# A change to a kernel

A Trainium2 kernel in Tile. Each change is traced through the code before it is run; then its result is given, and at the end why.

## The inputs

From the reference program:

~~~python
D_MODEL = 1024
BATCH = 1
SEQ = 512
DEPTH = 1
CTX_LEN = 256
GRID_W = 64
EPS = 1e-6
HG_HEADS = 4
HG_DK = 128
HG_DV = 128
HG_KDIM = HG_HEADS * HG_DK
HG_WIDTH = HG_HEADS * HG_DV
CHUNK = 32
HY_WIDTH = 512
HY_SHORT = 3
HY_EMB = 33
HY_FILTER_HIDDEN = 64
HY_FILTER_SCALE = 0.05
HY_DECAY_TARGET = 1e-2
HY_FAST_PCT = 0.3
HY_SLOW_PCT = 1.5
SPLIT_POINTS = (HG_KDIM, 2 * HG_KDIM, 3 * HG_KDIM, 3 * HG_KDIM + HG_WIDTH,
                3 * HG_KDIM + 2 * HG_WIDTH, 3 * HG_KDIM + 2 * HG_WIDTH + 3 * HY_WIDTH)
IN_WIDTH = 3 * HG_KDIM + 2 * HG_WIDTH + 3 * HY_WIDTH + 2 * D_MODEL
N_GROUPS = 4
EXPERTS_PER_GROUP = 8
TOP_K = 2
D_EXPERT = 512
kernel_name = "hybrid_hgrn2_hyena_hmoe_dit_block"
F32 = jnp.float32
~~~

## The kernel

This version passes the check below. Parts that the changes do not touch are left out, as marked.

~~~python
import math
from contextlib import ExitStack
import concourse.bass as bass
import concourse.tile as tile
from concourse import mybir
from concourse.bass import ds
from concourse._compat import with_exitstack
F32 = mybir.dt.float32
F32R = mybir.dt.float32r
BF = mybir.dt.bfloat16
I32 = mybir.dt.int32
AF = mybir.ActivationFunctionType
OP = mybir.AluOpType
AX = mybir.AxisListType
P = 128
T = 512
NT = 4
TC = 256
D = 1024
KD = 8
H = 4
EPS = 1e-6
NE = 32
CAP = 64
NEXTRA = 15
NA = 19
NB = 23
NJ = 14
NU = 3
N8 = 10
FIX = 4
W1 = 8
# ... lines 33 to 35 left out
ORD = (5, 3, 2, 7, 6, 0, 4, 1)
LEAD = 2
BIG = 16
LAG = 4
ADA = 2
NV = 5
NW = 12
LK = (4, 2)
PN = ()
K0 = 12
K1 = 0
PLAN = (26, 28, 36, 38, 44, 54, 57, 62, 76, 80, 84, 94, 112)
TWO_PI_HI = 6.28125
TWO_PI_LO = 2.0 * math.pi - 6.28125
MAGIC = 12582912.0
C_ID, C_MF, C_MD, C_ONE, C_TRI, C_TOK, C_WT, C_I32, C_HALF, C_N = 0, 128, 256, 288, 416, 544, 548, 580, 612, 614
@with_exitstack
def kernel_body(ctx: ExitStack, tc: tile.TileContext, a, out, dbg=None):
    nc = tc.nc
    V, G = nc.vector, nc.gpsimd
    dbg = dbg or {}
    PSUM = bass.MemoryType.PSUM
    NOSYNC = mybir.DependencyInfo(mybir.DependencyClass.NoSync, mybir.DependencyReason.DATA)
    def dump(name, tile_ap, idx=None):
        if name in dbg:
            dst = dbg[name] if idx is None else dbg[name][idx]
            nc.sync.dma_start(dst, tile_ap)
    const = ctx.enter_context(tc.tile_pool(name="const", bufs=1))
    dram = ctx.enter_context(tc.tile_pool(name="dram", bufs=1, space=bass.MemoryType.DRAM))
    pp = ctx.enter_context(tc.tile_pool(name="pp", bufs=1, space=PSUM))
    base = ctx.enter_context(tc.tile_pool(name="base", bufs=1))
    mid = ctx.enter_context(tc.tile_pool(name="mid", bufs=1))
    front = ExitStack()
    fp = front.enter_context(tc.tile_pool(name="front", bufs=1))
    def ps_mm(shape=(P, 512)):
        return pp.tile(list(shape), F32, name="ps_mm", tag="mm", bufs=4)
    def ps_t(shape=(P, 512)):
        return pp.tile(list(shape), F32, name="ps_t", tag="t", bufs=4)
    def th(name, shape=(P, 512), dt=F32):
        return fp.tile(list(shape), dt, name=name, tag="h", bufs=NB)
    def tj(name, shape=(P, 512), dt=F32):
        return fp.tile(list(shape), dt, name=name, tag="j", bufs=NJ)
    def ts(name, shape=(P, 512), dt=F32):
        return fp.tile(list(shape), dt, name=name, tag="s", bufs=3)
    def ta(name, shape=(P, 2, 512), dt=F32):
        return mid.tile(list(shape), dt, name=name, tag="a", bufs=NA)
    def unit(name, shape, dt=F32):
        return base.tile(list(shape), dt, name=name, tag="w8", bufs=NU)
    gate, users = [None], []
    def act(o, i, f, **kw):
        r = nc.scalar.activation(o, i, f, **kw)
        if f not in (AF.Copy, AF.Identity, AF.Square):
            users.append(r)
            if gate[0] is not None:
                tc.add_manual_dep(r.ins, gate[0].ins.name, NOSYNC, reason="activation table")
        return r
    def act_set(name):
        p = nc.scalar.preload_act_table_set(name)
        for r in users:
            tc.add_manual_dep(p.ins, r.ins.name, NOSYNC, reason="activation table")
        users.clear()
        gate[0] = p
    EXPLN, SIGM, SILU = "natural_log_exp_and_others", "sigmoid_and_others", "silu_and_others"
    def mm(o, l, r, start=True, stop=True):
        nc.tensor.matmul(o, l, r, start=start, stop=stop)
    def mm3(o, l, r, start, stop):
        mm(o, l[1], r[0], start, False)
        mm(o, l[0], r[1], False, False)
        mm(o, l[0], r[0], False, stop)
    def split(view, shape):
        hi = fp.tile(list(shape), F32R, name="wh", tag="wh", bufs=2)
        lo = fp.tile(list(shape), F32R, name="wl", tag="wl", bufs=2)
        act(hi, view, AF.Copy)
        V.tensor_sub(lo, view, hi)
        return hi, lo
    def later(r):
        return tc.keep_in_program_order(r)
    cst = const.tile([P, C_N], F32, name="cst")
# ... lines 114 to 118 left out
    cT = const.tile([P, 2, KD], F32, name="cT")
# ... lines 120 to 128 left out
    eps_t = const.tile([P, 1], F32, name="eps_t")
# ... lines 130 to 146 left out
    zero = const.tile([P, 512], BF, name="zero")
    V.memset(zero, 0.0)
    def warm(n):
        p = ps_t()
        for i in range(n):
            mm(p, zero[:, 0:P], zero)
    V.tensor_copy(fw[0:33, 0, 64:P], fw[0:33, 0, 0:64])
    V.tensor_copy(fw[0:64, 1, 64:P], fw[0:64, 1, 0:64])
    pf = const.tile([P, 4], F32, name="pf")
    prm = const.tile([P, P], F32, name="prm", tag="prm")
    def cw(w, n):
        return prm[:, w * 12 + n:w * 12 + n + 1]
    def cb(n):
        return prm[:, 36 + n:37 + n]
    def hyd(n):
        return prm[:, 48 + n:49 + n]
    ng = prm[:, 68:69]
    xs_d = dram.tile([T, D], F32, name="xs_d")
    mrow_d = dram.tile([4, D], F32, name="mrow_d")
    ada_v = a["ada_w"][0].rearrange("(p k) n -> p k n", k=KD)
    w_in_v = a["w_in"][0].rearrange("(k p) n -> p k n", p=P)
    def columns2(c0, c1):
        w = unit("wi", (P, 2, KD, P))
        nc.sync.dma_start(w[:, 0], w_in_v[:, :, c0:c0 + P])
        nc.sync.dma_start(w[:, 1], w_in_v[:, :, c1:c1 + P])
        return w[:, 0], w[:, 1]
    def columns(c0):
        w = unit("wi", (P, KD, 256))
        nc.sync.dma_start(w, w_in_v[:, :, c0:c0 + 256])
        return w[:, :, 0:P], w[:, :, P:2 * P]
# ... lines 177 to 188 left out
    for k in range(KD):
        if k == NU:
            for m in range(4):
                nc.sync.dma_start(tabf[m], a["k_tabf"][:, m])
        aws.append(unit("aw", (P, 2048)))
        nc.sync.dma_start(aws[k], ada_v[:, k, 0:2048])
    firsts = columns2(2560, 3072)
    pada = ps_mm()
    def ada_row(k):
        for j in range(4):
            mm(pada[32 * j:32 * j + 32], ccs[:, k, :], aws[k][:, j * 512:(j + 1) * 512], k == 0, k == KD - 1)
    order = ExitStack()
    order.enter_context(tc.manual_schedule(engines={mybir.EngineType.PE, mybir.EngineType.DVE}))
    warm(W1)
    pz = ps_t()
    mm(pz, fw[0:33, 0], zT[0:33])
# ... lines 205 to 208 left out
    ccs = const.tile([P, KD, 32], F32, name="ccs")
    V.memset(ccs, 0.0)
    act_set(SILU)
    for j in range(2):
        act(ccs[:, :, j], cT[:, j, :], AF.Silu)
    def sin_layer(ps, b, f, nm):
        x = tj(nm + "a")
        V.tensor_scalar(x, ps, pf[:, b:b + 1], pf[:, f:f + 1], op0=OP.add, op1=OP.mult)
        n = tj(nm + "n")
        V.tensor_scalar(n, x, 1.0 / (2.0 * math.pi), MAGIC, op0=OP.mult, op1=OP.add)
        V.tensor_scalar(n, n, MAGIC, None, op0=OP.subtract)
        V.scalar_tensor_tensor(x, n, -TWO_PI_HI, x, op0=OP.mult, op1=OP.add)
        V.scalar_tensor_tensor(x, n, -TWO_PI_LO, x, op0=OP.mult, op1=OP.add)
        V.tensor_scalar(x, x, 3.1415925, -3.1415925, op0=OP.min, op1=OP.max)
        s = tj(nm + "s")
        act(s, x, AF.Sin)
        return s
# ... lines 226 to 233 left out
    h2f = sin_layer(pz, 2, 3, "f2")
    warm(W3)
    act_set(EXPLN)
    def rstd_of(x, nm, junk, n=D):
        ss = const.tile([P, 1], F32, name=nm + "s", tag="st", bufs=8)
        act(junk, x, AF.Square, accum_out=ss)
        act(ss, ss, AF.Ln, scale=1.0 / n, bias=eps_t)
        r = const.tile([P, 1], F32, name=nm + "r", tag="st", bufs=8)
        act(r, ss, AF.Exp, scale=-0.5)
        return r
    hp, hm, xn = [], [], []
    def filters(m):
        for j, (dst, nm) in enumerate(((hp, "hp"), (hm, "hm"))):
            ph = ps_t()
            mm(ph, h2f[:, m * P:(m + 1) * P], w3[:, j])
            x = tj(f"{nm}{m}")
            V.tensor_mul(x, ph, dec[m])
            dst.append(x)
    def normed(i):
        r = rstd_of(xts[i], "x", th("junk", (P, D), BF))
        xn.append(ta("xn", (P, D)))
        V.tensor_scalar(xn[i], xts[i], r, None, op0=OP.mult)
    def dft_steps(b, srcs_c, srcs_s, new, r, hold=False):
        for cs, src in ((0, srcs_c), (2, srcs_s)):
            p2 = []
            for par in range(2):
                p = ps_mm() if hold and cs and not par else ps_t()
                for aa in range(2):
                    mm(p, tabf[cs + par][:, aa, b * P:(b + 1) * P], src[par * 2 + aa], aa == 0, aa == 1)
                p2.append(p)
                if par == 0:
# ... lines 265 to 277 left out
    def dft(b, srcs_c, srcs_s, new):
        r = []
        for _ in dft_steps(b, srcs_c, srcs_s, new, r):
            pass
        return r
    def new_a():
        t = ta("spec")
        return t[:, 0], t[:, 1]
# ... lines 286 to 313 left out
    VLO = (0, 2, 4, 6)
    def turned(k, pool):
        p = pool()
        for i in range(NT):
            nc.tensor.transpose(p[:, i * P:(i + 1) * P], xn[i][:, k * P:(k + 1) * P], ident)
        return p
# ... lines 320 to 328 left out
    gc = const.tile([P, 2, KD], F32, name="gc", tag="gc")
    sc = const.tile([P, 2, KD], F32, name="sc")
    def by_k(x):
        return x.rearrange("p (j k) -> p k j", k=4)
    def shift_scale(j):
        V.tensor_add(by_k(sc[:, j]), pc[:, :, 0, :, j], by_k(prm[:, 81:89]))
        V.tensor_add(by_k(gc[:, j]), pc[:, :, 1, :, j], by_k(prm[:, 89:97]))
        V.scalar_tensor_tensor(gc[:, j], gc[:, j], 1.0, prm[:, 73:81], op0=OP.add, op1=OP.mult)
# ... lines 337 to 340 left out
    ws = [[fp.tile([P, KD, P], F32R, name=n, tag=n, bufs=2) for n in ("wh", "wl")] for w in firsts]
    pair = [ps_mm() for w in ws]
    def high(j):
        act(ws[j][0], firsts[j], AF.Copy)
    def low(j, eng):
        eng.tensor_sub(ws[j][1], firsts[j], ws[j][0])
    def partial(j, k):
        hi, lo = ws[j]
        mm3(pair[j], (hi[:, k], lo[:, k]), (hT[k][:, 0], hT[k][:, 1]), k == 0, k == KD - 1)
    raw = []
    def ready(k):
        if k + 5 < KD:
            pre.append(turned(k + 5, (ps_t, ps_mm, ps_t)[k]))
        raw.append(ts("hraw"))
        g, s = gc[:, 0, k:k + 1], sc[:, 0, k:k + 1]
        V.tensor_scalar(raw[k], pre[k], g, s, op0=OP.mult, op1=OP.add)
        hT.append(ta("hT", dt=F32R))
        act(hT[k][:, 0], pre[k], AF.Identity, scale=g, bias=s)
    def rest(k):
        (V if k in VLO else G).tensor_sub(hT[k][:, 1], raw[k], hT[k][:, 0])
# ... lines 361 to 380 left out
    def parts_of(w):
        return split(w, (P, KD, P))
    def times_x(w):
        p = ps_mm()
        for k in range(KD):
            mm3(p, (w[0][:, k], w[1][:, k]), (hT[k][:, 0], hT[k][:, 1]), k == 0, k == KD - 1)
        return p
    def times_ctx(w):
        q = ps_mm((P, TC))
        for k in range(KD):
            mm3(q, (w[0][:, k], w[1][:, k]), (hcT[k // 2][:, k % 2, 0], hcT[k // 2][:, k % 2, 1]), k == 0, k == KD - 1)
        return q
    def proj(w):
        return times_x(parts_of(w))
    def conv3(u, p, n):
        act(u, p, AF.Identity, scale=cw(1, n), bias=cb(n))
        V.scalar_tensor_tensor(u[:, 1:T], p[:, 0:T - 1], cw(0, n), u[:, 1:T], op0=OP.mult, op1=OP.add)
        V.scalar_tensor_tensor(u[:, 0:T - 1], p[:, 1:T], cw(2, n), u[:, 0:T - 1], op0=OP.mult, op1=OP.add)
# ... lines 399 to 423 left out
    def weights():
        for j in range(1, 4):
            yield from columns2(2560 + P * j, 3072 + P * j)
        for j in range(0, 4, 2):
            yield from columns(3584 + P * j)
        for h in range(4):
            yield from columns2(512 + P * h, 1024 + P * h)
            yield from columns2(1536 + P * h, P * h)
        for c in range(2):
            yield from columns(2048 + 256 * c)
# ... lines 434 to 438 left out
    def evac(n, p):
        if n < 8:
            j = n // 2
            if n % 2 == 0:
                conv3(u[j], p, j)
            else:
                x1 = tj("x1")
                conv3(x1, p, 4 + j)
                G.tensor_mul(u[j], u[j], x1)
        else:
            conv3(x0[n - 8], p, n)
    wsrc = weights()
    seq = [parts_of(next(wsrc))]
    evac(0, pair[0])
    ncx = norm_ctx()
    last = pair[1]
    def advance(n):
        nonlocal last
        p = times_x(seq.pop(0))
        seq.append(parts_of(next(wsrc)))
        evac(n - 1, last)
        last = p
# ... lines 461 to 465 left out
    last = times_x(seq.pop(0))
    seq.append(parts_of(next(wsrc)))
    ut = []
    for m in range(4):
# ... lines 470 to 479 left out
    Y = []
# ... lines 481 to 503 left out
    def new_j():
        return tj("dx"), tj("dy")
    seq.append(parts_of(next(wsrc)))
    r0 = dft(0, ut, ut, new_j)
    y0 = product(0, r0)
    evac(8, last)
    next(y0)
    last = times_x(seq.pop(0))
    seq.append(parts_of(next(wsrc)))
    next(y0)
    r1 = dft(1, ut, ut, new_j)
# ... lines 515 to 517 left out
    last = times_x(seq.pop(0))
    seq.append(parts_of(next(wsrc)))
    next(y1)
    evac(10, last)
    last = times_x(seq.pop(0))
    seq.append(parts_of(next(wsrc)))
    next(y1)
    next(y1)
    evac(11, last)
    Z, ZC, VB, VC, Q, S = {}, {}, {}, {}, {}, {}
    def gate_of(h, d, w):
        p, q = times_x(w), times_ctx(w)
        if d == 0:
            ZC[h] = tj("zc", (P, 2, TC))
        Z[d, h] = tj("z")
        act(Z[d, h], p, AF.Copy)
        V.tensor_copy(ZC[h][:, d], q)
    gate_of(0, 0, seq.pop(0))
    yb = []
    for j in range(4):
# ... lines 538 to 553 left out
        yb.append((hl[:, 0], hl[:, 1]))
    seq.append(parts_of(next(wsrc)))
    gate_of(0, 1, seq.pop(0))
    order.close()
    order.enter_context(tc.manual_schedule(engines={mybir.EngineType.PE}))
    seq.append(parts_of(next(wsrc)))
    lbc = const.tile([P, 3, 8], F32, name="lbc")
    mx = const.tile([P, 8], F32, name="lbm")
    V.tensor_max(mx, prm[:, 52:60], prm[:, 60:68])
    e01 = const.tile([P, 2, 8], F32, name="lbe")
# ... lines 564 to 570 left out
    def lb(d, h):
        return lbc[:, 0, d * 4 + h:d * 4 + h + 1]
    def oml(d, h):
        return lbc[:, 1, d * 4 + h:d * 4 + h + 1]
    smask = fp.tile([P, T + 32], F32, name="smask")
# ... lines 576 to 578 left out
    def steps_x(w, p):
        for k in range(KD):
            mm3(p, (w[0][:, k], w[1][:, k]), (hT[k][:, 0], hT[k][:, 1]), k == 0, k == KD - 1)
            yield 2
    def steps_ctx(w, q):
        for k in range(KD):
            mm3(q, (w[0][:, k], w[1][:, k]), (hcT[k // 2][:, k % 2, 0], hcT[k // 2][:, k % 2, 1]), k == 0, k == KD - 1)
            yield 1
    def following():
        seq.extend(parts_of(w) for w in [next(wsrc, None)] if w is not None)
    def value_query(h):
        w, p, q = seq.pop(0), ps_mm(), ps_mm((P, TC))
# ... lines 591 to 616 left out
    def gate_steps(h, d):
        w, p, q = seq.pop(0), ps_mm(), ps_mm((P, TC))
        yield from steps_x(w, p)
        Z[d, h] = tj("z")
        act(Z[d, h], p, AF.Copy)
        yield from steps_ctx(w, q)
        following()
        if d == 0:
            ZC[h] = tj("zc", (P, 2, TC))
        V.tensor_copy(ZC[h][:, d], q)
    gr = []
    def readout_gates():
        for n in range(4):
            w, p = seq.pop(0), ps_mm()
            yield from steps_x(w, p)
            following()
            x = tj("g")
            act(x, p, AF.Copy)
            gr.append(x)
    def sig_head(h):
        act_set(SIGM)
        sgc = th("sgc", (P, 2, TC))
        act(sgc, ZC[h], AF.Sigmoid)
        act(ZC[h], ZC[h], AF.Sigmoid, scale=-1.0)
        sg = []
        for d in range(2):
            sg.append(th("sg"))
            act(sg[d], Z[d, h], AF.Sigmoid)
            act(Z[d, h], Z[d, h], AF.Sigmoid, scale=-1.0)
        act_set(EXPLN)
        for d in range(2):
            act(sgc[:, d], sgc[:, d], AF.Ln, scale=oml(d, h), bias=lb(d, h))
            act(sg[d], sg[d], AF.Ln, scale=oml(d, h), bias=lb(d, h))
        return sgc, sg
    at = fp.tile([P, 4, P], F32, name="at", tag="at")
    atd = fp.tile([P, 4, 32], F32, name="atd")
# ... lines 653 to 681 left out
    def r4(x):
        return x.rearrange("p (b l c) -> p b l c", l=4, c=32)
    def r16(x):
        return x.rearrange("p (j c) -> p j c", c=32)
    def gla(d, h, lf):
# ... lines 687 to 699 left out
        E = const.tile([P, 4, 4], F32, name="E", tag="E", bufs=2)
# ... lines 701 to 711 left out
        F = const.tile([P, 4, 16], F32, name="F", tag="F", bufs=2)
# ... lines 713 to 732 left out
        KU = th("KU")
# ... lines 734 to 825 left out
    def readout(h):
        ot, sq = late.pop(0)
        act(sq, sq, AF.Ln, bias=eps_t)
        act(sq, sq, AF.Exp, scale=-0.5)
        V.tensor_mul(ot, ot, sq)
        O[h] = ot
    O, late = {}, []
    def fill(h):
        yield from value_query(h)
        if h < 3:
            for d in range(2):
                yield from gate_steps(h + 1, d)
        else:
            yield from readout_gates()
    PLACES = PLAN
    at_, pos = [], 0
    for h in range(4):
# ... lines 843 to 847 left out
        for cost in fill(h):
            pos += cost
            while at_ and at_[0][0] <= pos:
                _, hh, c = at_.pop(0)
                next(c, None)
                if late:
                    readout(hh)
    while at_:
        _, hh, c = at_.pop(0)
        next(c, None)
    if late:
# ... lines 859 to 861 left out
    def branch_cols(j, c0):
        w = unit("wp", (P, 4, 512))
        nc.sync.dma_start(w, wp_v[j][:, :, c0:c0 + 512])
        return [w[:, :, i * P:(i + 1) * P] for i in range(4)]
    def times_y(w, y):
        p = ps_mm()
        for k in range(4):
            mm3(p, (w[0][:, k], w[1][:, k]), y[k], k == 0, k == 3)
        return p
    ada = dict(n=0, loads=[], full=[])
    def ada_load():
        n = ada["n"]
        ada["n"] += 1
        if n < 2 * KD:
            c0 = 2048 + 2048 * (n // KD)
            ws = [th("ada") for j in range(4)]
            for j in range(4):
                nc.sync.dma_start(ws[j], ada_v[:, n % KD, c0 + j * 512:c0 + (j + 1) * 512])
            ada["loads"].append((n, ws))
    def ada_step():
        n, ws = ada["loads"].pop(0)
        half, k = divmod(n, KD)
        if k == 0:
            ada["acc"] = [th("acc") for j in range(4)]
        for w, acc in zip(ws, ada["acc"]):
            if k == 0:
                V.tensor_scalar(acc, w, ccs[:, k, 0:1], None, op0=OP.mult)
            else:
                V.scalar_tensor_tensor(acc, w, ccs[:, k, 0:1], acc, op0=OP.mult, op1=OP.add)
        if k == KD - 1:
            ada["full"].append((ada["acc"], half))
        ada_load()
    def ada_end():
        if not ada["full"]:
            return
        acc, half = ada["full"].pop(0)
        c0 = 2048 + 2048 * half
        brow = th("brow")
        G.memset(brow, 0.0)
# ... lines 901 to 905 left out
        V.scalar_tensor_tensor(mr, p, float(P), brow, op0=OP.mult, op1=OP.add)
        nc.scalar.dma_start(mrow_d.rearrange("m (j n) -> (m j) n", n=512)[4 * half:4 * half + 4], mr[0:128:32])
    def halves(hi, lo, w):
        act(hi, w, AF.Copy)
        V.tensor_sub(lo, w, hi)
        return hi, lo
    def gates():
        wg, wb = {}, {}
        def gate_cols(j, n):
            if j < 2:
                wg[j, n] = columns((5120, 4096)[j] + n * P)
        gate_cols(0, 0)
        for j in range(2):
            wb[j, 0] = branch_cols(1 - j, 0)
            for n in range(8):
# ... lines 921 to 930 left out
                if n == 3:
                    wb[j, 4] = branch_cols(1 - j, 4 * P)
    act_set(SIGM)
    order.enter_context(tc.manual_schedule(engines={mybir.EngineType.PE, mybir.EngineType.DVE}))
    for i in range(ADA):
# ... lines 936 to 938 left out
    def advance(f, y=None):
        p = f(seq.pop(0)) if y is None else f(seq.pop(0), y)
        seq.extend(w for w in [next(gsrc, None)] if w is not None)
        return p
    ya, gb = [], []
# ... lines 944 to 964 left out
    def out_raw(kk, hf):
        w = unit("wo", (P, 4, 512))
        nc.sync.dma_start(w, w_out_v[:, 4 * kk:4 * kk + 4, hf * 512:(hf + 1) * 512])
        return w
    def row(m, tile_):
        nc.gpsimd.dma_start(tile_, mrow_d[m:m + 1, :].to_broadcast([P, D]))
# ... lines 971 to 974 left out
    c0 = const.tile([P, 36], F32, name="c0")
    nc.sync.dma_start(c0[:, 0:4], a["moe_router_g_b"].to_broadcast([P, 4]))
    nc.sync.dma_start(c0[:, 4:36], a["moe_router_e_b"].rearrange("o g e -> o (g e)").to_broadcast([P, 32]))
    L = const.tile([P, NT, 36], F32, name="L")
    ss = const.tile([P, 2, NT], F32, name="ss")
    mk = const.tile([P, 3, KD], F32, name="mk")
    mp = const.tile([P, 3, KD], F32, name="mp")
# ... lines 982 to 988 left out
        for hf in range(2):
# ... lines 990 to 1008 left out
    def mixed(n):
        hl = ta("mix", dt=F32R)
        act(hl[:, 0], es[n], AF.Copy)
        V.tensor_sub(hl[:, 1], es[n], hl[:, 0])
        mix.append((hl[:, 0], hl[:, 1]))
# ... lines 1014 to 1033 left out
    mixed(7)
    act_set(EXPLN)
    raw1 = [out_raw(kk, 1) for kk in range(2)]
    xacc = []
# ... lines 1038 to 1056 left out
    def steps(g, n=KD):
        for i in range(n):
            next(g)
# ... lines 1060 to 1078 left out
    def next_wo1():
        k = len(wo1)
        if k < 6:
            hl = tj("woh", dt=F32R), tj("wol", dt=F32R)
        else:
            hl = fp.tile([P, 2, 512], F32R, name="wo", tag=("wh", "wl")[k - 6], bufs=2)
            hl = hl[:, 0], hl[:, 1]
        w = raw1[k // 4][:, k % 4]
        G.tensor_mul(w, w, gt1[1])
        wo1.append(halves(*hl, w))
    def beside(o, r):
        steps(o, 4)
        next(r)
        steps(o, 2)
        next(r)
        steps(o, 2)
# ... lines 1095 to 1099 left out
    V.tensor_scalar(ss[:, 0], ss[:, 0], 1.0 / D, EPS, op0=OP.mult, op1=OP.add)
    wsrc = [a["moe_w_gate"][0].rearrange("g j (p k) f -> (g j) p k f", k=8),
            a["moe_w_up"][0].rearrange("g j (p k) f -> (g j) p k f", k=8),
            a["moe_w_down"][0].rearrange("g j (p k) d -> (g j) p k d", k=4)]
    def fetch_a(u, e, half):
        w = [ta("ew", (P, 2, 512)) for i in range(2)]
        for i in range(2):
            nc.sync.dma_start(w[i], wsrc[u][e][:, 4 * half + 2 * i:4 * half + 2 * i + 2])
        return [w[i // 2][:, i % 2] for i in range(4)]
    AA = const.tile([P, 2, NT, NE], BF, name="AA", tag="prm")
    A, A1 = AA[:, 0], AA[:, 1]
    gm3 = const.tile([P, 3, NT], F32, name="gm3", tag="gc")
    gm, m12 = gm3[:, 0], gm3[:, 1:3]
    rs = fp.tile([P, 512], F32, name="rs", tag="at")
# ... lines 1114 to 1149 left out
    def finish(i):
        yield from router(i, 1)
        r = const.tile([P, 1], F32, name="r2", tag="st", bufs=8)
# ... lines 1153 to 1180 left out
    next(f[1])
    for n in range(KD - LEAD):
        steps(g[2], 1)
        steps(g[3], 1)
        if n < 2:
            next(f[1])
        if n == 2:
            for _ in ro[0]:
                next(ro[1], None)
            next(f[0])
            next(f[1])
    steps(g[3], LEAD - 1)
    next(f[2])
    steps(g[3], 1)
    next(f[2])
    next(f[2])
    next(f[3])
    steps(ro[2], R2)
    next(f[3])
    next(f[3])
    for _ in ro[3]:
        next(ro[2], None)
    warm(W4)
    pq = ps_t((P, NT + 1, NE))
    mm(pq, zero[:, 0:P], zero[:, 0:(NT + 1) * NE], True, False)
    mm(pq[:, 0:NT], tri_b, A, False, False)
    for i in range(NT):
        mm(pq[:, i + 1:], one_b, A[:, i:i + 1].to_broadcast([P, NT - i, NE]), False, i == NT - 1)
    dump("L", L)
    front.close()
    stream = ctx.enter_context(tc.tile_pool(name="stream", bufs=1, reuse_waits="tile"))
    post = ctx.enter_context(tc.tile_pool(name="post", bufs=1, reuse_waits="tile"))
    def pt_(name, shape, tag=None, bufs=1, dt=F32):
        return post.tile(list(shape), dt, name=name, tag=tag or name, bufs=bufs)
    def unit2(name, shape, n):
        if n < NV:
            return stream.tile(list(shape), F32, name=name, tag="va", bufs=NV)
        return post.tile(list(shape), F32, name=name, tag="vb", bufs=N8 - NV)
    gt2 = ta("gt2", (P, D))
    iota = pt_("iota", (P, T))
    G.iota(iota, pattern=[[1, T]], base=1, channel_multiplier=0, allow_small_or_imprecise_dtypes=True)
    next(f[2])
    next(f[3])
    row(3, gt2)
    i32 = cst[:, C_I32:C_I32 + 32]
    def rt(name, shape, dt=F32):
        return pt_(name, [P] + list(shape), dt=dt)
    def one_hot(pl, n, apart=False):
        oh = pt_("oh", (P, NT, 4, CAP), "oh", 1, F32R)
        for i, k in [(i, 1) for i in range(NT)] if apart else [(0, NT)]:
            V.tensor_tensor(oh[:, i:i + k, 0:n], iota[:, None, None, 0:CAP].to_broadcast([P, k, n, CAP]),
                            pl[:, i:i + k, :, None].to_broadcast([P, k, n, CAP]), op=OP.is_equal)
        return oh
    place = rt("place", (NT, NE))
    V.scalar_tensor_tensor(place, pq[:, 0:NT], 1.0, A, op0=OP.add, op1=OP.mult)
    oh0 = one_hot(place[:, :, 0:4], 4, True)
    order.close()
    cnt = rt("cnt", (NE,))
    V.tensor_copy(cnt, pq[:, NT])
    eg = rt("eg", (NT, 4))
    V.tensor_tensor(eg, L[:, :, 0:4], gm[:, :, None].to_broadcast([P, NT, 4]), op=OP.subtract)
    act(eg, eg, AF.Exp)
    ptop = rt("ptop", (NT,))
    V.tensor_reduce(ptop, eg, axis=AX.X, op=OP.add)
    V.reciprocal(ptop, ptop)
    W = rt("W", (2, NT))
    V.tensor_sub(W[:, 1], m12[:, 1], m12[:, 0])
    act(W[:, 1], W[:, 1], AF.Exp)
    V.tensor_scalar(W[:, 0], W[:, 1], 1.0, None, op0=OP.add)
    V.reciprocal(W[:, 0], W[:, 0])
    V.tensor_mul(W[:, 0], W[:, 0], ptop)
    V.tensor_mul(W[:, 1], W[:, 0], W[:, 1])
    aux = rt("aux", (NT, NE, 2))
    V.tensor_copy(aux[:, :, :, 0], cst[:, C_TOK:C_TOK + 4][:, :, None].to_broadcast([P, NT, NE]))
    t1 = pt_("t1", [P, NT, NE], "r32", 2)
    V.tensor_tensor(t1, A1, W[:, 0][:, :, None].to_broadcast([P, NT, NE]), op=OP.mult)
    t2 = pt_("t2", [P, NT, NE], "r32", 2)
    V.tensor_tensor(t2, A, A1, op=OP.subtract)
    V.tensor_tensor(t2, t2, W[:, 1][:, :, None].to_broadcast([P, NT, NE]), op=OP.mult)
    V.tensor_add(aux[:, :, :, 1], t1, t2)
    act_set(SILU)
    ring = [0]
    swap = {}
    def expert(s):
        if s < FIX:
            return s
        if s not in swap:
            swap[s] = nc.values_load(ids[0:1, s:s + 1], engines=[mybir.EngineType.SP], min_val=0, max_val=NE - 1)
        return swap[s]
    def fetch(u, e, half):
        k = 4 if u < 2 else 2
        n = ring[0] % (NU + N8)
        ring[0] += 1
        w = unit("ew", (P, k, 2048 // k)) if n < NU else unit2("ew", (P, k, 2048 // k), n - NU)
        ks = slice(k * half, k * half + k)
        if isinstance(e, int):
            nc.sync.dma_start(w, wsrc[u][e][:, ks])
        else:
            nc.sync.dma_start(w, wsrc[u][ds(e, 1)].rearrange("o p k f -> (o p) k f")[:, ks])
        return [w[:, i] for i in range(k)]
    def load2(u, j):
        r = [[], []]
        for half in range(2):
            for hh in range(2):
                r[hh] += early[hh] if u == 1 and half == 1 and j == 0 else fetch(u, expert(2 * j + hh), half)
        return r
    def slot_info(oh, sel, auxs):
        p = ps_t((P, 2))
        for hh in range(2):
            for i in range(NT):
                mm(p[64 * hh:64 * hh + 64], oh[:, i, sel[hh]].bitcast(F32), auxs[hh][:, i, :], i == 0, i == NT - 1)
        si = pt_("si", (P, 4), "si", 4)
        V.tensor_copy(si[:, 0:2], p)
        return si
    def spread(si, half=None):
        o = pt_("ohw", (P, T), "ohw", 2, F32R)
        if half is None:
            V.tensor_scalar(o, iota, si[:, 0:1], None, op0=OP.is_equal)
        else:
            V.tensor_scalar(o, iota, si[:, 0:1], half, op0=OP.is_equal, op1=OP.mult)
        return o
    def gather(oh, n, xg, ks):
        for k in range(*ks, 2):
            p = ps_t((P, 2, 4, CAP))
            for j in range(2):
                for i in range(NT):
                    for part in (1, 0):
                        mm(p[:, j, 0:n], hh2[i][part][:, k + j::8], oh[:, i, 0:n], i == 0 and part == 1,
                           i == NT - 1 and part == 0)
            for j in range(2):
                g, s = (mp[:, m, k + j:k + j + 1] for m in (1, 0))
                for m in range(0, n, 2):
                    w = min(2, n - m)
                    o = xg[m // 2][:, k + j, 0:w * CAP].rearrange("p (a b) -> p a b", b=CAP)
                    if m == 0:
                        act(o, p[:, j, m:m + w], AF.Identity, scale=g, bias=s)
                    else:
                        V.tensor_scalar(o, p[:, j, m:m + w], g, s, op0=OP.mult, op1=OP.add)
    def infos(oh, q):
        return [slot_info(oh, (2 * m, 2 * m + 1), [aux[:, :, 4 * q + 2 * m + hh] for hh in range(2)])
                for m in range(2)]
    def prepare(q):
        oh = one_hot(place[:, :, 4 * q:4 * q + 4], 4)
        xg = [ta("xg", (P, KD, P)) for m in range(2)]
        gather(oh, 4, xg, (0, KD))
        return list(zip(xg, infos(oh, q)))
    def hidden(j, xg, more=None, xe=None):
        gu, ge = [], []
        for u in range(2):
            w = load2(u, j)
            p = ps_mm()
            for k in range(KD):
                if k == 4 and more is not None:
                    more()
                    more = None
                for hh in range(2):
                    mm(p[64 * hh:64 * hh + 64], xg[:, k, 64 * hh:64 * hh + 64], w[hh][k], k == 0, k == KD - 1)
            gu.append(p)
            if xe is not None:
                ge.append(one_mm(xe, w[0]))
        hd = pt_("hd", (P, 512), "hid", 1)
        act(hd, gu[0], AF.Silu)
        V.tensor_mul(hd, hd, gu[1])
        return hd if xe is None else (hd, one_hidden(ge))
    def turn(hd):
        p = ps_t((P, 4, P))
        for k in range(4):
            nc.tensor.transpose(p[:, k], hd[:, k::4], ident)
        hT = pt_("hT", (P, 4, P), "hT", 1)
        act(hT, p, AF.Copy)
        return hT
    def parts(yf, n):
        yh, yl = ta("yh", dt=F32R), ta("yl", dt=F32R)
        for hf in range(n):
            act(yh[:, hf], yf[:, hf], AF.Copy)
            G.tensor_sub(yl[:, hf], yf[:, hf], yh[:, hf])
        return yh, yl
    def down(j, hT, si, he=None, sie=None):
        w = load2(2, j)
        py = [ps_mm() for hf in range(2)]
        for k in range(4):
            for hf in range(2):
                for hh in range(2):
                    mm(py[hf][64 * hh:64 * hh + 64], hT[:, k, 64 * hh:64 * hh + 64],
                       w[hh][k][:, hf * 512:(hf + 1) * 512], k == 0, k == 3)
        yf = ta("y")
        for hf in range(2):
            V.scalar_tensor_tensor(yf[:, hf], py[hf], si[:, 1:2], gt2[:, hf * 512:(hf + 1) * 512],
                                   op0=OP.mult, op1=OP.mult)
        yh, yl = parts(yf, 2)
        if he is not None:
            one_add(sie, *one_down(he, w[0], sie))
        return si, yh, yl
    def add(i, hf, ow, yh, yl):
        p = ps_t()
        mm(p, ow[:, i * P:(i + 1) * P], yl, True, False)
        mm(p, ow[:, i * P:(i + 1) * P], yh, False, True)
        xs = xacc[i][:, hf * 512:(hf + 1) * 512]
        V.tensor_add(xs, xs, p)
    def add_back(si, yh, yl):
        ow = spread(si)
        for i in range(NT):
            for hf in range(2):
                add(i, hf, ow, yh[:, hf], yl[:, hf])
    def one_gather(pl, au):
        oh = one_hot(pl, 1)
        xe = ta("xe", (P, KD, P))
        gather(oh, 1, [xe], (0, KD))
        return xe, slot_info(oh, (0, 0), [au, au])
    def one_mm(xe, w):
        p = ps_mm((P, P, 2))
        for k in range(KD):
            for hh in range(2):
                mm(p[64 * hh:64 * hh + 64], xe[:, k, 0:CAP],
                   w[k].rearrange("p (c k) -> p c k", k=4)[:, :, 2 * hh:2 * hh + 2], k == 0, k == KD - 1)
        return p
    def one_hidden(ge):
        t = ta("he").rearrange("p a b -> p (a b)")
        hd, hT = t[:, 0:256].rearrange("p (c k) -> p c k", k=2), t[:, 256:512].rearrange("p (k a b) -> p k a b", k=2, a=2)
        act(hd, ge[0], AF.Silu)
        V.tensor_mul(hd, hd, ge[1])
        p = ps_t((P, 2, 2, CAP))
        for k in range(2):
            nc.tensor.transpose(p[:, k], hd[:, :, k], ident)
        act(hT, p, AF.Copy)
        return hT
    def one_down(hT, w, si):
        py = ps_mm()
        for k in range(4):
            for hf in range(2):
                mm(py[64 * hf:64 * hf + 64], hT[:, k % 2, k // 2], w[k][:, hf * 512:(hf + 1) * 512], k == 0, k == 3)
        yf = ta("y")
        for hf in range(2):
            r = slice(64 * hf, 64 * hf + 64)
            V.scalar_tensor_tensor(yf[r, 0], py[r], si[r, 1:2], gt2[r, hf * 512:(hf + 1) * 512],
                                   op0=OP.mult, op1=OP.mult)
        return parts(yf, 1)
    def one_add(si, yh, yl):
        for hf in range(2):
            ow = spread(si, cst[:, C_HALF + hf:C_HALF + hf + 1])
            for i in range(NT):
                add(i, hf, ow, yh[:, 0], yl[:, 0])
    def extra(n):
        q = pt_("q", (P, NT, NE), "r32", 2)
        V.tensor_scalar(q[:, 0], xo[:, 1], n, None, op0=OP.is_le)
        V.scalar_tensor_tensor(q[:, 0], xo[:, 2], n, q[:, 0], op0=OP.is_gt, op1=OP.mult)
        s = pt_("s", (P, 4), "xs", 1)
        V.scalar_tensor_tensor(q[:, 1], q[:, 0], 1.0, idf, op0=OP.mult, op1=OP.mult, accum_out=s[:, 0:1])
        V.tensor_scalar(q[:, 1], xo[:, 1], n, -1.0, op0=OP.subtract, op1=OP.add)
        V.scalar_tensor_tensor(q[:, 2], q[:, 1], float(CAP), q[:, 0], op0=OP.mult, op1=OP.mult, accum_out=s[:, 1:2])
        ei = pt_("ei", (P, 1), "ei", 1, I32)
        V.tensor_copy(ei, s[:, 0:1])
        e = nc.values_load(ei[0:1, 0:1], engines=[mybir.EngineType.SP], min_val=0, max_val=NE - 1)
        t = pt_("t", (P, NT, NE), "r32", 2)
        au = pt_("au", (P, NT, 2), "xau", 1)
        pl = pt_("pl", (P, NT, 1), "xpl", 1)
        qb = q[:, 0][:, None, :].to_broadcast([P, NT, NE])
        V.tensor_copy(au[:, :, 0], aux[:, :, 0, 0])
        V.tensor_tensor(t, aux[:, :, :, 1], qb, op=OP.mult)
        V.tensor_reduce(au[:, :, 1], t, axis=AX.X, op=OP.add)
        V.tensor_tensor(t, place, qb, op=OP.mult)
        V.tensor_reduce(pl[:, :, 0], t, axis=AX.X, op=OP.add)
        V.tensor_scalar(pl, pl, s[:, 1:2], None, op0=OP.add)
        xe, si = one_gather(pl, au)
        ge = [one_mm(xe, fetch(u, e, 0) + fetch(u, e, 1)) for u in range(2)]
        one_add(si, *one_down(one_hidden(ge), fetch(2, e, 0) + fetch(2, e, 1), si))
    xgs = [ta("xg", (P, KD, P)) for m in range(2)]
    gather(oh0, 4, xgs, (0, 4))
    hd = hidden(0, xgs[0], lambda: gather(oh0, 4, xgs, (4, KD)))
    ready = list(zip(xgs, infos(oh0, 0)))
    cm = rt("cm", (NE,))
    V.scalar_tensor_tensor(cm, i32, float(FIX), cnt, op0=OP.is_ge, op1=OP.mult)
    tm = rt("tm", (2,))
    sel = rt("sel", (2, NE))
    V.tensor_reduce(tm[:, 0:1], cm, axis=AX.X, op=OP.max)
    V.tensor_scalar(cm, cm, tm[:, 0:1], -64.0, op0=OP.is_ge, op1=OP.mult)
    V.tensor_add(cm, cm, i32)
    V.tensor_reduce(tm[:, 1:2], cm, axis=AX.X, op=OP.min)
    V.tensor_scalar(sel[:, 0], cm, tm[:, 1:2], None, op0=OP.is_equal)
    V.tensor_scalar(sel[:, 1], sel[:, 0], -1.0, 1.0, op0=OP.mult, op1=OP.add)
    def exchange(x, n, nm):
        sb, nb = (sel[:, m][:, None, :].to_broadcast([P, n, NE]) for m in range(2))
        t = pt_("t", (P, NT, NE), "r32", 2)[:, 0:n]
        v = rt(nm, (n, 2))
        V.tensor_tensor(t, x, sb, op=OP.mult)
        V.tensor_reduce(v[:, :, 0], t, axis=AX.X, op=OP.add)
        V.tensor_copy(v[:, :, 1], x[:, :, BIG])
        V.tensor_tensor(t, sb, v[:, :, 1:2].to_broadcast([P, n, NE]), op=OP.mult)
        V.tensor_tensor(x, x, nb, op=OP.mult)
        V.tensor_tensor(x, x, t, op=OP.add)
        V.tensor_copy(x[:, :, BIG], v[:, :, 0])
    idf = rt("idf", (NE,))
    V.tensor_copy(idf, i32)
    exchange(idf[:, None, :], 1, "xi")
    ids = rt("ids", (NE,), I32)
    V.tensor_copy(ids, idf)
    exchange(place, NT, "xp")
    exchange(aux[:, :, :, 1], NT, "xa")
    exchange(cnt[:, None, :], 1, "xc")
    V.tensor_scalar(cnt[:, BIG:BIG + 1], cnt[:, BIG:BIG + 1], -float(CAP), None, op0=OP.add)
    xo = rt("xo", (3, NE))
    V.tensor_scalar(xo[:, 0], cnt, float(CAP), None, op0=OP.is_gt)
    for m in range(2, T // CAP):
        V.scalar_tensor_tensor(xo[:, 0], cnt, float(m * CAP), xo[:, 0], op0=OP.is_gt, op1=OP.add)
    one_n = rt("one_n", (NE,), BF)
    V.memset(one_n, 1.0)
    V.tensor_tensor_scan(xo[:, 2], one_n, xo[:, 0], 0.0, op0=OP.mult, op1=OP.add)
    V.tensor_sub(xo[:, 1], xo[:, 2], xo[:, 0])
    nxi = rt("nxi", (1,), I32)
    V.tensor_copy(nxi, xo[:, 2, NE - 1:NE])
    def fetch_last(hf):
        r = []
        for hh in range(2):
            n = ring[0] % (NU + N8)
            ring[0] += 1
            r.append(unit("ew", (P, 4, 512)) if n < NU else unit2("ew", (P, 4, 512), n - NU))
        src = [wsrc[2][ds(expert(NE - 2 + hh), 1)].rearrange("o p k f -> (o p) k f") for hh in range(2)]
        for k in range(0, 4, LK[hf]):
            for hh in range(2):
                nc.sync.dma_start(r[hh][:, k:k + LK[hf]], src[hh][:, k:k + LK[hf], hf * 512:(hf + 1) * 512])
        return r
    JB = BIG // 2
    xg, si = ready.pop(0)
    y, be, bs = None, None, None
    for j in range(NE // 2):
        if j % 2 == 1 and j < NE // 2 - 1:
            ready += prepare((j + 1) // 2)
        if j == JB - 1:
            pb_ = rt("pb_", (NT, 1))
            V.tensor_scalar(pb_, place[:, :, BIG:BIG + 1], -float(CAP), None, op0=OP.add)
            be, bs = one_gather(pb_, aux[:, :, BIG])
        if j == NE // 2 - 1:
            break
        hT = turn(hd)
        if y is not None:
            add_back(*y)
        if j == JB:
            y = down(j, hT, si, he, bs)
        else:
            y = down(j, hT, si)
        xg, si = ready.pop(0)
        if j + 1 == JB:
            hd, he = hidden(j + 1, xg, xe=be)
        else:
            hd = hidden(j + 1, xg)
    fgr = ta("fgr", (P, D))
    nc.sync.dma_start(fgr[0:1], a["final_norm_g"][None, :])
    wd = [fetch_last(hf) for hf in range(2)]
    add_back(*y)
    V.tensor_scalar(place[:, :, BIG], place[:, :, BIG], -float(CAP), None, op0=OP.add)
    nx = rt("nx", (1,))
    V.memset(nx, -1.0)
    rv = nc.values_load(nxi[0:1, 0:1], min_val=0, max_val=NEXTRA)
    with tc.If(rv > 0):
        with tc.For_i(0, NEXTRA, 1):
            V.tensor_scalar(nx, nx, 1.0, None, op0=OP.add)
            extra(nx)
    act_set(EXPLN)
    order.enter_context(tc.manual_schedule(engines={mybir.EngineType.PE, mybir.EngineType.DVE}))
    V.tensor_scalar(fgr[0:1], fgr[0:1], float(P), None, op0=OP.mult)
    fg = [ps_mm() for hf in range(2)]
    for hf in range(2):
        mm(fg[hf], ones_m[0:1], fgr[0:1, hf * 512:(hf + 1) * 512])
    fs = ta("fs")[:, 0]
    act(fs, fg[0], AF.Copy)
    hT = turn(hd)
    ow = spread(si).bitcast(F32)
    yf = ta("y")
    sf = const.tile([P, 2, NT], F32, name="sf", tag="ss")
    o = [ta("o", (P, D)) for i in range(NT)]
    py = [ps_mm() for hf in range(2)]
    def last_down(hf, ks):
        for k in ks:
            for hh in range(2):
                mm(py[hf][64 * hh:64 * hh + 64], hT[:, k, 64 * hh:64 * hh + 64], wd[hf][hh][:, k], k == 0, k == 3)
    def scaled(hf):
        V.scalar_tensor_tensor(yf[:, hf], py[hf], si[:, 1:2], gt2[:, hf * 512:(hf + 1) * 512],
                               op0=OP.mult, op1=OP.mult)
    def half_of(x, hf):
        return x[:, hf * 512:(hf + 1) * 512]
    def last_add(i, hf):
        xs = half_of(xacc[i], hf)
        V.tensor_add(xs, xs, ps[i])
        act(half_of(o[i], hf), xs, AF.Square, accum_out=sf[:, hf, i:i + 1])
        if hf == 0:
            G.tensor_mul(xs, xs, fs)
    def normed(i):
        r = const.tile([P, 1], F32, name="r3", tag="st", bufs=8)
        act(r, sf[:, 1, i:i + 1], AF.Ln, scale=1.0 / D, bias=sf[:, 0, i:i + 1])
        act(r, r, AF.Exp, scale=-0.5)
        if i in PN:
            G.tensor_scalar(half_of(o[i], 0), half_of(xacc[i], 0), r, None, op0=OP.mult)
        else:
            act(half_of(o[i], 0), half_of(xacc[i], 0), AF.Copy, scale=r)
        V.scalar_tensor_tensor(half_of(o[i], 1), half_of(xacc[i], 1), r, fg[1], op0=OP.mult, op1=OP.mult)
        nc.sync.dma_start(out[0, i * P:(i + 1) * P], o[i])
    warm(K0)
    ps = [ps_t() for i in range(NT)]
    last_down(0, range(4))
    scaled(0)
    yh, yl = ta("yh", dt=F32R)[:, 0], ta("yl", dt=F32R)[:, 0]
    act(yh, yf[:, 0], AF.Copy)
    G.tensor_sub(yl, yf[:, 0], yh)
    last_down(1, range(2))
    last_down(1, range(2, 4))
    for i in range(NT):
        mm(ps[i], ow[:, i * P:(i + 1) * P].bitcast(F32R), yh, True, False)
        mm(ps[i], ow[:, i * P:(i + 1) * P].bitcast(F32R), yl, False, True)
    for i in range(3):
        last_add(i, 0)
    scaled(1)
    last_add(3, 0)
    V.tensor_scalar(sf[:, 0], sf[:, 0], 1.0 / D, EPS, op0=OP.mult, op1=OP.add)
    for i in range(NT):
        mm(ps[i], ow[:, i * P:(i + 1) * P], yf[:, 1])
    for i in range(NT):
        last_add(i, 1)
        if i > 0:
            normed(i - 1)
    normed(NT - 1)
    order.close()
_INS = ['x', 'c', 'ctx', 'c_ctx', 'ada_w', 'ada_b', 'norm1_g', 'norm2_g', 'w_in', 'hgrn_lb', 'hgrn_norm_g',
        'hy_conv_w', 'hy_conv_b', 'hy_filt_w1', 'hy_filt_b1', 'hy_filt_freq1', 'hy_filt_w2', 'hy_filt_b2',
        'hy_filt_freq2', 'hy_filt_w3', 'hy_d', 'w_proj_a', 'w_proj_b', 'w_out', 'moe_router_g_w',
        'moe_router_g_b', 'moe_router_e_w', 'moe_router_e_b', 'moe_w_gate', 'moe_w_up', 'moe_w_down',
        'final_norm_g']
def constants():
    import numpy as np
    from ml_dtypes import bfloat16 as bf
    f = np.float32
    p = np.arange(P)
    cst = np.zeros((P, C_N), f)
    cst[:, C_ID:C_ID + P] = np.eye(P)
    cst[:, C_MF:C_MF + P] = p[:, None] <= p[None, :]
    cst[:, C_MD:C_MD + 32] = p[:, None] % 32 >= np.arange(32)[None, :]
    cst[:, C_ONE:C_ONE + P] = 1.0 / P
    cst[:, C_TRI:C_TRI + P] = p[:, None] < p[None, :]
    cst[:, C_TOK:C_TOK + 4] = np.arange(4)[None, :] * P + p[:, None] + 1
    cst[:, C_I32:C_I32 + 32] = np.arange(32)[None, :]
    cst[:, C_HALF] = p < 64
    cst[:, C_HALF + 1] = p >= 64
    cst[:, C_WT:C_WT + NE] = NE - np.arange(NE)[None, :]
    q = D // 4
    om = (f(1.0) / np.power(f(10000.0), np.arange(q, dtype=f) / f(q), dtype=f)).astype(f)
    def emb(n):
        g = (np.arange(n, dtype=f)[:, None] * om[None, :]).astype(np.float64)
        return np.concatenate([np.sin(g), np.cos(g)], axis=1).astype(f)
    t = np.arange(T)
    e = emb(8)
    parts = []
    for _ in range(3):
        parts.append(e.astype(bf))
        e = e - parts[-1].astype(f)
    hot = (np.arange(8)[:, None] == t[None, :] // 64).astype(bf)
    row = np.stack([np.concatenate(parts), np.concatenate([hot] * 3)], axis=1)
    cpos = emb(64)[p % 64]
    order = np.concatenate([2 * np.arange(256), 2 * np.arange(256) + 1])
    tl = np.linspace(0.0, 1.0, T, dtype=f)
    bands = 16
    ang = ((f(2.0 * math.pi) * np.arange(T, dtype=f) / f(T))[:, None]
           * np.linspace(1e-4, bands - 1, bands, dtype=f)[None, :]).astype(np.float64)
    z = np.concatenate([tl[:, None], np.cos(ang), -np.sin(ang)], axis=1).astype(f)
    z = np.ascontiguousarray(z[order].T)
    dl = np.abs(np.linspace(math.log(1e-2) / 1.5, math.log(1e-2) / 0.3, 512, dtype=f))
    dec = np.exp((-tl[:, None] * dl[None, :]).astype(np.float64)).astype(f)[order].reshape(4, P, 512)
    fr = (2 * np.arange(256) + 1)[:, None]
    te = 2 * np.arange(256)[None, :]
    th = [((fr * (te + s)) % 2048) * (np.pi / 1024.0) for s in (0, 1)]
    mats = [np.cos(th[0]), np.cos(th[1]), np.sin(th[0]), np.sin(th[1])]
    tabf = np.stack([m.T.reshape(2, P, 256).transpose(1, 0, 2) for m in mats], axis=1).astype(f)
    tabi = np.stack([(m / 512.0).reshape(2, P, 256).transpose(1, 0, 2) for m in mats], axis=1).astype(f)
    return {k: np.ascontiguousarray(v) for k, v in
            dict(k_cst=cst, k_row=row, k_cpos=cpos, k_z=z, k_dec=dec, k_tabf=tabf, k_tabi=tabi).items()}
def build(nc, inputs, dbg_shapes=None):
    import numpy as _np
    arrays, aps = {}, {}
    for name in _INS:
        arrays[f"in_{name}_dram"] = _np.ascontiguousarray(inputs[name])
    for name, v in constants().items():
        arrays[f"in_{name}_dram"] = v
    for key, v in arrays.items():
        aps[key[3:-5]] = nc.dram_tensor(key, v.shape, mybir.dt.from_np(v.dtype), kind="ExternalInput").ap()
    out = nc.dram_tensor("out_0_dram", (1, T, D), F32, kind="ExternalOutput").ap()
    dbg = {k: nc.dram_tensor(f"dbg_{k}", s, F32, kind="ExternalOutput").ap() for k, s in (dbg_shapes or {}).items()}
    with tile.TileContext(nc) as tc:
        kernel_body(tc, aps, out, dbg)
    return arrays
def kernel(**inputs):
    import concourse.bacc as _bacc
    from concourse.bass_utils import run_bass_kernel_spmd as _run
    nc = _bacc.Bacc("TRN2", target_bir_lowering=False, num_devices=1)
    arrays = build(nc, inputs)
    r = _run(nc, [arrays], core_ids=[0])
    return r.results[0]["out_0_dram"]
~~~

## The check

Each version is built for the chip and then run in the instruction-level simulator with its race detector on. The run must end, and the outputs must be finite and agree with the reference within bounds. A version can fail by a data race, a semaphore race, a deadlock, NaN or inf, wrong values, a read of memory that it has not written, or a refusal by the build. The simulator fills memory that was never written with NaN and refuses most reads of bytes that still belong to an earlier tile. Tile gives a tile its slot at its first write; tiles of one tag take their slots in the order in which the code first writes them, while other ready work may be reordered; a deadlock over slots is found when the kernel is built. The race detector takes semaphore waits and drains, with what follows from them, as order. Queue order serves between TensorE's matmuls and transposes, except in the row-tile case below; on another engine it does not order a compute instruction's write after an earlier compute instruction's read, whatever the distance. It also counts as data races, when nothing orders them, two engines on one PSUM bank and 32-partition quadrant, reads included; two matmuls from different row tiles of one tiling mode into one bank and quadrant; and two Pool instructions in which different Q7 cores both read or both write the same 16 partitions, the cores being counted from each operand's start partition. A wait on an engine's compute instruction covers its earlier compute instructions. Most reads of SBUF or PSUM bytes last written under another tensor's name are refused, padding included.

## Change 1, to the kernel above

~~~diff
--- before.py
+++ after.py
@@ -1324,10 +1324,10 @@
         xg = [ta("xg", (P, KD, P)) for m in range(2)]
         gather(oh, 4, xg, (0, KD))
         return list(zip(xg, infos(oh, q)))
-    def hidden(j, xg, more=None, xe=None):
+    def hidden(j, xg, more=None, xe=None, ws=None):
         gu, ge = [], []
         for u in range(2):
-            w = load2(u, j)
+            w = load2(u, j) if ws is None else ws[u]
             p = ps_mm()
             for k in range(KD):
                 if k == 4 and more is not None:
@@ -1442,8 +1442,16 @@
         V.tensor_reduce(pl[:, :, 0], t, axis=AX.X, op=OP.add)
         V.tensor_scalar(pl, pl, s[:, 1:2], None, op0=OP.add)
         xe, si = one_gather(pl, au)
-        ge = [one_mm(xe, fetch(u, e, 0) + fetch(u, e, 1)) for u in range(2)]
-        one_add(si, *one_down(one_hidden(ge), fetch(2, e, 0) + fetch(2, e, 1), si))
+        def matrix(u):
+            r = []
+            for half in range(2):
+                k = 4 if u < 2 else 2
+                w = wd[u % 2][half].rearrange("p a b -> p (a b)").rearrange("p (k f) -> p k f", k=k)
+                nc.sync.dma_start(w, wsrc[u][ds(e, 1)].rearrange("o p k f -> (o p) k f")[:, k * half:k * half + k])
+                r += [w[:, i] for i in range(k)]
+            return r
+        ge = [one_mm(xe, matrix(u)) for u in range(2)]
+        one_add(si, *one_down(one_hidden(ge), matrix(2), si))
     xgs = [ta("xg", (P, KD, P)) for m in range(2)]
     gather(oh0, 4, xgs, (0, 4))
     hd = hidden(0, xgs[0], lambda: gather(oh0, 4, xgs, (4, KD)))
@@ -1488,17 +1496,15 @@
     V.tensor_sub(xo[:, 1], xo[:, 2], xo[:, 0])
     nxi = rt("nxi", (1,), I32)
     V.tensor_copy(nxi, xo[:, 2, NE - 1:NE])
+    def last_units():
+        n = ring[0] % (NU + N8)
+        ring[0] += 1
+        return unit("ew", (P, 4, 512)) if n < NU else unit2("ew", (P, 4, 512), n - NU)
     def fetch_last(hf):
-        r = []
-        for hh in range(2):
-            n = ring[0] % (NU + N8)
-            ring[0] += 1
-            r.append(unit("ew", (P, 4, 512)) if n < NU else unit2("ew", (P, 4, 512), n - NU))
         src = [wsrc[2][ds(expert(NE - 2 + hh), 1)].rearrange("o p k f -> (o p) k f") for hh in range(2)]
         for k in range(0, 4, LK[hf]):
             for hh in range(2):
-                nc.sync.dma_start(r[hh][:, k:k + LK[hf]], src[hh][:, k:k + LK[hf], hf * 512:(hf + 1) * 512])
-        return r
+                nc.sync.dma_start(wd[hf][hh][:, k:k + LK[hf]], src[hh][:, k:k + LK[hf], hf * 512:(hf + 1) * 512])
     JB = BIG // 2
     xg, si = ready.pop(0)
     y, be, bs = None, None, None
@@ -1509,8 +1515,6 @@
             pb_ = rt("pb_", (NT, 1))
             V.tensor_scalar(pb_, place[:, :, BIG:BIG + 1], -float(CAP), None, op0=OP.add)
             be, bs = one_gather(pb_, aux[:, :, BIG])
-        if j == NE // 2 - 1:
-            break
         hT = turn(hd)
         if y is not None:
             add_back(*y)
@@ -1519,13 +1523,15 @@
         else:
             y = down(j, hT, si)
         xg, si = ready.pop(0)
+        if j + 1 == NE // 2 - 1:
+            break
         if j + 1 == JB:
             hd, he = hidden(j + 1, xg, xe=be)
         else:
             hd = hidden(j + 1, xg)
-    fgr = ta("fgr", (P, D))
-    nc.sync.dma_start(fgr[0:1], a["final_norm_g"][None, :])
-    wd = [fetch_last(hf) for hf in range(2)]
+    wl = [load2(u, NE // 2 - 1) for u in range(2)]
+    wd = [[last_units() for hh in range(2)] for hf in range(2)]
+    ids_last = [expert(NE - 2 + hh) for hh in range(2)]
     add_back(*y)
     V.tensor_scalar(place[:, :, BIG], place[:, :, BIG], -float(CAP), None, op0=OP.add)
     nx = rt("nx", (1,))
@@ -1535,16 +1541,21 @@
         with tc.For_i(0, NEXTRA, 1):
             V.tensor_scalar(nx, nx, 1.0, None, op0=OP.add)
             extra(nx)
-    act_set(EXPLN)
+    fgr = ta("fgr", (P, D))
+    nc.sync.dma_start(fgr[0:1], a["final_norm_g"][None, :])
+    for hf in range(2):
+        fetch_last(hf)
     order.enter_context(tc.manual_schedule(engines={mybir.EngineType.PE, mybir.EngineType.DVE}))
     V.tensor_scalar(fgr[0:1], fgr[0:1], float(P), None, op0=OP.mult)
+    ow = spread(si).bitcast(F32)
     fg = [ps_mm() for hf in range(2)]
     for hf in range(2):
         mm(fg[hf], ones_m[0:1], fgr[0:1, hf * 512:(hf + 1) * 512])
     fs = ta("fs")[:, 0]
     act(fs, fg[0], AF.Copy)
+    hd = hidden(NE // 2 - 1, xg, ws=wl)
+    act_set(EXPLN)
     hT = turn(hd)
-    ow = spread(si).bitcast(F32)
     yf = ta("y")
     sf = const.tile([P, 2, NT], F32, name="sf", tag="ss")
     o = [ta("o", (P, D)) for i in range(NT)]
@@ -1574,7 +1585,6 @@
             act(half_of(o[i], 0), half_of(xacc[i], 0), AF.Copy, scale=r)
         V.scalar_tensor_tensor(half_of(o[i], 1), half_of(xacc[i], 1), r, fg[1], op0=OP.mult, op1=OP.mult)
         nc.sync.dma_start(out[0, i * P:(i + 1) * P], o[i])
-    warm(K0)
     ps = [ps_t() for i in range(NT)]
     last_down(0, range(4))
     scaled(0)
~~~

### Trace

**Step 1. Hunks.**
- `hidden` gains `ws`, so weights may come preloaded instead of from `load2`.
- `extra` stops calling `fetch`. `matrix(u)` loads into views of `wd` (tag va).
- `fetch_last` no longer creates tiles; `last_units` does.
- The main loop breaks at j = 14, after `down` and the pop, so `hidden(15)` leaves the loop.
- Before the `If`: `wl` (8 units), `wd` (4 units) and `ids_last`. The `fgr` DMA moves behind it.
- After the `If`: `fgr`, `fetch_last`, manual order, `ow`, `fg`, `fs`, `hidden(15, ws=wl)`, `act_set(EXPLN)`, `turn`.
- `warm(K0)` is removed.

**Step 2. Loop indices.** Does pair 15 still get its data? `ready` starts with pairs 0 and 1, and pair 0 is popped before the loop. Trip 0 pops 1. Trip 1 prepares (1), adding 2 and 3, and pops 2. Trip 7 makes `be`, and since `j + 1 == JB` it calls `hidden(8, xg, xe=be)`. Trip 13 prepares (7), adding 14 and 15, and pops 14. Trip 14 runs `turn(hd)` on hidden 14, `add_back` of 13 and `down(14)`, pops 15 and breaks. The old trip 15 did nothing but break, because `j < NE // 2 - 1` already excluded `prepare`. `y` is then 14's result and is added by `add_back(*y)`. Each pair is added once.

**Step 3. Weight ring.** Can 12 held units overrun their slots? `load2(u, 15)` makes 2 halves × 2 experts = 4 units per matrix, hence 8 for u = 0, 1; the `early` case needs j == 0. `wd` adds 4. These are 12 consecutive ring indices modulo `NU + N8` = 13, so no index repeats: at most 3 fall in w8, 5 in va, 5 in vb, which are exactly the buffer counts. Earlier occupants, including the 4 units of `load2(2, 14)`, are freed by matmuls that do not wait for the new units. No later code takes ring units, since `extra` no longer fetches. No slot cycle arises.

**Step 4. First-write order of `wd`.** Creation order is wd[0][0], wd[0][1], wd[1][0], wd[1][1]. In the body, `matrix(0)` writes wd[0][0] and wd[0][1], and `matrix(1)` writes wd[1][0] and wd[1][1]. That is the same order, behind the `wl` DMAs. `matrix(2)` reuses wd[0] after `one_mm` of u = 0 read it; these are tracked tile accesses, so the write waits.

**Step 5. Shapes in `matrix`.** A unit is (P,4,512), flattened to 2048. For u < 2, k = 4 gives (P,4,512), and the source `[:, 4*half:4*half+4]` is p × 4 × 512. For u = 2, k = 2 gives (P,2,1024), and the source is p × 2 × 1024. `r` has 8 entries for gate and up, which `one_mm` needs, and 4 entries 1024 wide for `one_down`. Everything fits in 8 KiB per unit. `wd` is bound before `extra(nx)` is called, so the closure resolves.

**Step 6. Trips of the runtime loop.** Trip 0 writes wd[0], wd[1], then wd[0] again. Trip 1 writes wd[0] after trip 0's `one_down` reads. The back edge drains all engines, which orders these. The last of 15 trips ends the same way, and the loop exit precedes `fetch_last`.

**Step 7. The branch not taken.** If `rv` is 0, who writes `wd`? `fetch_last` does: for hf = 0, LK is 4, one piece of 4 rows; for hf = 1, pieces 0:2 and 2:4. Both experts are covered and all four tiles are written whole before `last_down`, so nothing unwritten is read. A sharper question is the slot handover: the first write in code is inside the `If`, so a wait for the old occupant placed only there would be skipped. The old occupants are weights read by recent PE matmuls. Tile owns slot release and dependencies, and the printed lines do not show how it carries that wait past a skipped block. This stays as the residual risk; no printed line shows an actual omission.

**Step 8. Expert registers.** `load2(0, 15)` calls `expert(30)` and `expert(31)`, filling `swap` before the `If`. `ids_last` and `fetch_last` find them there. So no value is first loaded inside a conditional block. They are SP values and `nc.sync` uses them. The loop's own `e` is separate.

**Step 9. Tag "a".** Is a slot short in the loop? Formerly `fgr` was held across `extra` and pair 15's `xg` was not needed afterwards. Now `xg` is held and `fgr` is not: one for one, each 4 KiB. `extra` still takes xe, he, y, yh and yl. After the loop, `fgr` and `fs` follow; the `hh2` tiles have had their last gather, so `yf`, `yh`, `yl` and four `o` have room. `xg` frees after `hidden`.

**Step 10. PSUM tag mm, 4 buffers.** Order: fg[0], fg[1], gu[0], gu[1], py[0], py[1]. fg[1] stays until `normed`. fg[0] frees with `act(fs, fg[0], AF.Copy)`, which needs no later PE work, so py[0] gets it. py[1] takes gu[0]'s slot after Silu. PE reaches `turn` only behind `hidden`, and `hd` needs only ACT and DVE work listed before `turn`. On tag t, `turn` takes one bank, and the `hT` copy frees it for the four `ps`. The removed `warm` produced no value anyone reads.

**Step 11. DVE order and small tags.** The manual DVE order is fgr scale, `spread(si)`, `hd` multiply, then `scaled`. Tag ohw has 2 slots. `ow` takes one after earlier `add` matmuls, already ahead on PE. `si` for pair 15 is one of 4, live across the loop as before. `hid` has one buffer, and hidden 14 was read by `turn` in trip 14.

**Step 12. Activation tables.** The Silu of `hidden(15)` runs under the SILU gate, and `act_set(EXPLN)` now follows it and depends on it through `users`. `fs` is a Copy, which every set holds. The Ln and Exp in `normed` come after the new gate.

**Step 13. Values.** `hidden(15)` uses the weights of `expert(30)` and `expert(31)` and the same `xg`; the exchange ran before. `extra` does the same sums on the same matrices. `fgr[0:1]` alone is written and read, by a K = 1 matmul.

**Step 14. Weighing.** No certain fault was found. The riskiest new access is `fetch_last` writing `wd` when the block is skipped. Coverage closes by `for k in range(0, 4, LK[hf])`, and the handover rests on Tile's tracking. A data race or a slot problem there comes second. The forecast is a pass.

Verdict before the run: it passes the check (chance of passing: 74 in 100).

### Result

The version passed the check.

## Why change 1 passed

A near version deadlocked:

~~~text
DeadlockException: Deadlock detected!
Tile xe_8256 (needed by I-8212, BassTileConditionalBlock from kernel.py::1534) is waiting for a slot of tag 'a' of pool 'mid' (bufs=19); only 17 of that tag's slots are held (by fgr_8147, gt2_4814, h2h_4679, h2h_4683, h2h_4817, h2h_4823, h2l_4680, h2l_4684, h2l_4818, h2l_4824, xacc_4309, xacc_4311, xacc_4313, xacc_4315, xg_7815, yh_8141, yl_8142), but this control-flow block can't start until as many are free as its body uses.
If the tiles on a line above must be live at the same time, raise bufs= for their tag or give some of them another tag.
  line 1672, in kernel: arrays = build(nc, inputs)
  line 1665, in build: with tile.TileContext(nc) as tc:
~~~

From that version to this one:

~~~diff
--- before.py
+++ after.py
@@ -1443,6 +1443,14 @@
         V.tensor_scalar(pl, pl, s[:, 1:2], None, op0=OP.add)
         xe, si = one_gather(pl, au)
-        ge = [one_mm(xe, fetch(u, e, 0) + fetch(u, e, 1)) for u in range(2)]
-        one_add(si, *one_down(one_hidden(ge), fetch(2, e, 0) + fetch(2, e, 1), si))
+        def matrix(u):
+            r = []
+            for half in range(2):
+                k = 4 if u < 2 else 2
+                w = wd[u % 2][half].rearrange("p a b -> p (a b)").rearrange("p (k f) -> p k f", k=k)
+                nc.sync.dma_start(w, wsrc[u][ds(e, 1)].rearrange("o p k f -> (o p) k f")[:, k * half:k * half + k])
+                r += [w[:, i] for i in range(k)]
+            return r
+        ge = [one_mm(xe, matrix(u)) for u in range(2)]
+        one_add(si, *one_down(one_hidden(ge), matrix(2), si))
     xgs = [ta("xg", (P, KD, P)) for m in range(2)]
     gather(oh0, 4, xgs, (0, 4))
@@ -1489,15 +1497,13 @@
     nxi = rt("nxi", (1,), I32)
     V.tensor_copy(nxi, xo[:, 2, NE - 1:NE])
+    def last_units():
+        n = ring[0] % (NU + N8)
+        ring[0] += 1
+        return unit("ew", (P, 4, 512)) if n < NU else unit2("ew", (P, 4, 512), n - NU)
     def fetch_last(hf):
-        r = []
-        for hh in range(2):
-            n = ring[0] % (NU + N8)
-            ring[0] += 1
-            r.append(unit("ew", (P, 4, 512)) if n < NU else unit2("ew", (P, 4, 512), n - NU))
         src = [wsrc[2][ds(expert(NE - 2 + hh), 1)].rearrange("o p k f -> (o p) k f") for hh in range(2)]
         for k in range(0, 4, LK[hf]):
             for hh in range(2):
-                nc.sync.dma_start(r[hh][:, k:k + LK[hf]], src[hh][:, k:k + LK[hf], hf * 512:(hf + 1) * 512])
-        return r
+                nc.sync.dma_start(wd[hf][hh][:, k:k + LK[hf]], src[hh][:, k:k + LK[hf], hf * 512:(hf + 1) * 512])
     JB = BIG // 2
     xg, si = ready.pop(0)
@@ -1524,8 +1530,8 @@
         else:
             hd = hidden(j + 1, xg)
-    fgr = ta("fgr", (P, D))
-    nc.sync.dma_start(fgr[0:1], a["final_norm_g"][None, :])
     wl = [load2(u, NE // 2 - 1) for u in range(2)]
-    wd = [fetch_last(hf) for hf in range(2)]
+    wd = [[last_units() for hh in range(2)] for hf in range(2)]
+    ids_last = [expert(NE - 2 + hh) for hh in range(2)]
+    add_back(*y)
     V.tensor_scalar(place[:, :, BIG], place[:, :, BIG], -float(CAP), None, op0=OP.add)
     nx = rt("nx", (1,))
@@ -1536,4 +1542,8 @@
             V.tensor_scalar(nx, nx, 1.0, None, op0=OP.add)
             extra(nx)
+    fgr = ta("fgr", (P, D))
+    nc.sync.dma_start(fgr[0:1], a["final_norm_g"][None, :])
+    for hf in range(2):
+        fetch_last(hf)
     order.enter_context(tc.manual_schedule(engines={mybir.EngineType.PE, mybir.EngineType.DVE}))
     V.tensor_scalar(fgr[0:1], fgr[0:1], float(P), None, op0=OP.mult)
@@ -1544,5 +1554,5 @@
     fs = ta("fs")[:, 0]
     act(fs, fg[0], AF.Copy)
-    hd = hidden(NE // 2 - 1, xg, lambda: add_back(*y), ws=wl)
+    hd = hidden(NE // 2 - 1, xg, ws=wl)
     act_set(EXPLN)
     hT = turn(hd)
~~~

A tight place is tag `a` (19 buffers) at the `tc.If`. The message supplies the rule: the block "can't start until as many are free as its body uses". Beyond the tiles already held, the body of `extra` uses five such tiles: `xe`, `he`, `y`, `yh`, `yl`.

In the near version 17 slots were held: `fgr`, `gt2`, eight `h2h`/`h2l`, four `xacc`, `xg`, `yh`, `yl`. Two were free. `fgr` was loaded before the block and read after it. `yh` and `yl` waited for `lambda: add_back(*y)`, which ran in `hidden` behind the block. So the block and those releases waited on each other.

This version puts `add_back(*y)` before the `If` and `fgr = ta("fgr", (P, D))` after it. That frees three: 14 held, five free, which is an exact fit if each of the five tiles of `extra` is counted; the message does not print the block's number. `xg` now lives across the block, but the kernel before the change held `fgr` there, so the total is unchanged.

A second shortage likely waited in the near version (not run past the first message): `wl` and the loaded `wd` held 12 of 13 ring units, while `extra` still called `fetch`. Here `matrix` writes into the four `wd` tiles, first written in the block, all of tag va, beside eight units held by `wl`, one of them in va: four slots of va are free and four are needed. `fetch_last` then refills `wd` after it.

On a chip. No chip run of this version is shown, and a pass in the simulator leaves that open.

The trace in hindsight. The forecast was right. Step 9 decided it: it weighed `xg` against `fgr` as "one for one" and listed the five tiles of `extra`. It never formed the total, 14 held plus five, and did not know that the block waits at its start until as many slots are free as its body uses (at most five), so the tight fit went unseen. Step 3 closed the ring by noting that `extra` no longer fetches. Step 14 named the `wd` handover as riskiest, while a tight margin, zero if all five count, was in tag `a`. No step that decided the result is stated falsely. The result shows that the slot handover held on the path that the simulator run took; which branch of the `If` that was is not shown, so Step 7's doubt about a skipped block is settled only if the run skipped it. Step 7 rested on a guess about Tile's tracking and said so.

To carry over. When tiles are moved to live across a Tile `If` block, count the tag's slots held at its entry and add every slot its body uses beyond those already held; a tile whose release stands behind the block still counts as held.
